# A change to a kernel

A Trainium2 kernel in Tile. Each change is traced through the code before it is run; then its result is given, and at the end why.

## The inputs

From the reference program:

~~~python
D_MODEL = 1024
BATCH = 1
SEQ = 1024
DEPTH = 1
CHUNK = 64
Q_BLOCK = 128
A_HEADS = 8
A_HEAD_DIM = 64
A_WIDTH = A_HEADS * A_HEAD_DIM
IDX_HEADS = 4
IDX_DIM = 64
TOPK_MAX = 256
REL_BUCKETS = 32
REL_MAX_DIST = 128
SSM_GROUPS = 16
SSM_GROUP_CH = 16
SSM_WIDTH = SSM_GROUPS * SSM_GROUP_CH
SSM_STATE = 64
DT_MIN = 0.001
DT_MAX = 0.1
MEM_TOKENS = 256
MEM_HEADS = 4
MEM_HEAD_DIM = 64
MEM_WIDTH = MEM_HEADS * MEM_HEAD_DIM
N_BRANCHES = 3
FFN_DIM = 2816
NORM_EPS = 1e-6
IN_SPLITS = (A_WIDTH, A_HEAD_DIM, A_HEAD_DIM, IDX_HEADS * IDX_DIM, IDX_DIM, IDX_HEADS,
             SSM_WIDTH, MEM_WIDTH, N_BRANCHES * D_MODEL)
W_IN_COLS = (A_WIDTH + 2 * A_HEAD_DIM + IDX_HEADS * IDX_DIM + IDX_DIM + IDX_HEADS
             + SSM_WIDTH + MEM_WIDTH + N_BRANCHES * D_MODEL)
kernel_name = 'hybrid_dsa_s5_memory_macaron_block'
~~~

The reference program's inputs, by name, type and shape:

~~~text
x: float32 [1, 1024, 1024]
mem: float32 [1, 256, 1024]
ffn1_norm: float32 [1, 1024]
ffn1_w_in: float32 [1, 1024, 5632]
ffn1_w_out: float32 [1, 2816, 1024]
mix_norm: float32 [1, 1024]
w_in: float32 [1, 1024, 4548]
a_q_gain: float32 [1, 64]
a_k_gain: float32 [1, 64]
rel_bias: float32 [32, 8]
w_o_a: float32 [1, 512, 1024]
ssm_lambda_re: float32 [1, 16, 64]
ssm_lambda_im: float32 [1, 16, 64]
ssm_log_dt: float32 [1, 16]
ssm_b_re: float32 [1, 16, 64, 16]
ssm_b_im: float32 [1, 16, 64, 16]
ssm_c_re: float32 [1, 16, 16, 64]
ssm_c_im: float32 [1, 16, 16, 64]
ssm_d: float32 [1, 256]
w_glu: float32 [1, 256, 2048]
mem_norm: float32 [1, 1024]
w_mem_kv: float32 [1, 1024, 512]
m_q_gain: float32 [1, 64]
m_k_gain: float32 [1, 64]
w_o_m: float32 [1, 256, 1024]
w_out: float32 [1, 1024, 1024]
ffn2_norm: float32 [1, 1024]
ffn2_w_in: float32 [1, 1024, 5632]
ffn2_w_out: float32 [1, 2816, 1024]
final_norm: float32 [1, 1024]
~~~

## The kernel

This version passes the check below. Parts that the changes do not touch are left out, as marked.

~~~python
from contextlib import ExitStack, contextmanager
import concourse.bass as bass
import concourse.tile as tile
from concourse import mybir
from concourse._compat import with_exitstack
F32 = mybir.dt.float32
F16 = mybir.dt.float16
BF = mybir.dt.bfloat16
I32 = mybir.dt.int32
AF = mybir.ActivationFunctionType
OP = mybir.AluOpType
AX = mybir.AxisListType
PSUM = bass.MemoryType.PSUM
DRAM = bass.MemoryType.DRAM
P = 128
S = 1024
# ... lines 17 to 23 left out
INV_MUL = 2.0 ** 50
PI = 3.1415925
TWO_PI = (6.28125, 0.0019350051879882812, 3.019915981956753e-07)
LOG2E = 1.4426950408889634
LN2_HI, LN2_LO = 0.693359375, -2.12194440054690581e-4
# ... lines 29 to 38 stand in the diff
           (259, 260, 20), (260, 261, 21), (261, 262, 22), (262, 263, 23), (263, 267, 24), (267, 271, 25),
           (271, 278, 26), (278, 287, 27), (287, 301, 28), (301, 319, 29), (319, 346, 30), (346, 384, 31)]
def sp(ap):
    return ap.rearrange("p (a t) -> p a t", a=2)
class Engine:
# ... lines 44 to 53 left out
class Model:
    ENGINES = ("tensor", "vector", "scalar", "gpsimd", "sync")
    GRAIN = 2048
    def __init__(self, nc):
        self.nc = nc
        self.t = {n: 0.0 for n in self.ENGINES}
        self.dma, self.end = 0.0, 0.0
        self.wrote, self.used, self.last, self.slots, self.ring, self.free = {}, {}, {}, {}, {}, set()
        for n in self.ENGINES:
            setattr(self, n, Engine(self, n, getattr(nc, n)))
    def tile(self, t, bufs):
        ring = self.slots.setdefault(t.tensor.slot_key(), [])
        ring.append(t.tensor.name)
        if len(ring) > bufs:
            self.ring[t.tensor.name] = self.last.get(ring[-bufs - 1], 0.0)
        return t
    def grains(self, ap):
# ... lines 71 to 74 left out
        lo = (ap.offset % row if row else ap.offset) * size
        hi = lo + sum((c - 1) * st for st, c in list(ap.ap)[1:]) * size
        return [(n, g) for g in range(lo // self.GRAIN, hi // self.GRAIN + 1)]
# ... lines 78 to 91 left out
    def count(self, e, op, aps, acc):
        out, ins = aps[0], [a for a in aps[1:] if a is not acc]
        outs = [out] if acc is None else [out, acc]
        at = max([self.t[e]] + [self.ring.get(a.tensor.name, 0.0) for a in outs])
# ... lines 96 to 98 left out
        for a in outs:
            for g in self.grains(a):
                at = max([at] + [x for f, x in self.used.get(g, {}).items() if f != e])
        if op == "dma_start":
            self.t[e] = at + 0.06
            self.dma = max(self.dma, at) + 128 * max(out.free_size(), ins[0].free_size()) * 4 / 320e3
            end, e = self.dma + 2.2, "dma"
        else:
            end = self.t[e] = at + self.cost(e, op, out, ins) + (0.093 if acc is not None and e == "scalar" else 0.0)
            end += 0.12
        for a in outs:
            for g in self.grains(a):
                self.wrote[g] = max(self.wrote.get(g, 0.0), end)
        for a in outs + ins:
            for g in self.grains(a):
                self.used.setdefault(g, {})[e] = end
            n = a.tensor.name
            self.last[n] = max(self.last.get(n, 0.0), end)
        if out.space != bass.MemoryType.DRAM:
            self.end = max(self.end, end)
class Sched:
# ... lines 120 to 126 left out
    def add(self, gen, prio):
        self.threads.append([prio, self.t, None, gen])
# ... lines 129 to 136 left out
    def step(self, th):
        m = self.model
        th[1], th[2] = self.t, None
        m.end = self.t
# ... lines 141 to 145 left out
        for f in self.fired:
            self.ev[f] = m.end
        self.fired = []
        th[1] = self.t
        if then == "dep":
            th[1] = m.end
# ... lines 152 to 170 left out
class Seg:
    def __init__(self, parts, nk, cols, rows=None, mul=1.0, base=None):
        self.parts, self.nk, self.cols, self.rows, self.mul, self.base = parts, nk, cols, rows, mul, base
        self.n = nk * cols
class WBlock:
# ... lines 176 to 178 left out
        self.stage, self.at = 0, 0.0
    def rows_ready(self):
        return all(g.rows is None or g.rows.done for g in self.segs)
# ... lines 182 to 192 left out
    def sumsq(self):
        kb, nc = self.kb, self.kb.nc
        for g in self.segs:
            g.ss = kb.small.tile([P, 3], F32, name="wss", tag="wss", bufs=8)
            if g.rows is not None:
                g.rq = kb.small.tile([P, g.nk], F32, name="wrq", tag="wrq", bufs=4)
                for k in range(g.nk):
                    nc.scalar.activation(kb.junk(g.cols), g.w[:, k], AF.Square, accum_out=g.rq[:, k:k + 1])
                g.nss = 1
            else:
                g.nss = 0
                for c0 in range(0, g.n, S):
                    c1 = min(g.n, c0 + S)
                    nc.scalar.activation(kb.junk(c1 - c0), g.f[:, c0:c1], AF.Square, accum_out=g.ss[:, g.nss:g.nss + 1])
                    g.nss += 1
    def scale(self):
        kb, nc = self.kb, self.kb.nc
        for g in self.segs:
            if g.rows is not None:
                j = kb.small.tile([P, g.nk], F32, name="wj", tag="wj", bufs=2)
                nc.vector.scalar_tensor_tensor(j, g.rq, 1.0, g.rows.inv2, op0=OP.mult, op1=OP.mult,
                                               accum_out=g.ss[:, 0:1])
            t = kb.small.tile([P, 3], F32, name="wsc", tag="wsc", bufs=10)
# ... lines 216 to 221 left out
            if g.rows is not None:
                g.sc = kb.small.tile([P, g.nk], F32, name="wrs", tag="wrs", bufs=4)
                nc.vector.tensor_scalar(g.sc, g.rows.inv, g.s, None, op0=OP.mult)
        self.inv = self.segs[0].inv
    def split(self):
        kb, nc = self.kb, self.kb.nc
        hl = nc.tile(kb.whl.tile([P, 2 * self.n], F16, name="wh", tag="wh"), 3)
# ... lines 229 to 251 left out
class Stream:
    def __init__(self, sched):
        self.sched, self.blocks, self.seen, self.pos = sched, [], -1, {}
    def add(self, blocks):
        for b in blocks:
            self.pos[id(b)] = len(self.blocks)
            self.blocks.append(b)
# ... lines 259 to 265 left out
    def end(w):
# ... lines 267 to 289 left out
        nc.scalar.activation(view(kb.junk(S)), src, AF.Square, accum_out=t[:, 0:1])
# ... lines 291 to 298 left out
class Builder:
    def __init__(self, ctx, tc):
        self.ctx, self.tc, self.nc = ctx, tc, Model(tc.nc)
        en = ctx.enter_context
        self.const = en(tc.tile_pool(name="const", bufs=1))
        self.small = en(tc.tile_pool(name="small", bufs=2))
# ... lines 305 to 307 left out
        self.ps = None
        self.dram = en(tc.tile_pool(name="dram", bufs=1, space=DRAM))
        self.sched = Sched(self.nc)
# ... lines 311 to 316 left out
        self.ident = self.const.tile([P, P], F32, name="ident")
        nc.vector.tensor_scalar(self.ident, io, 0.0, None, op0=OP.is_equal)
# ... lines 319 to 322 left out
    def junk(self, n):
        return self.small.tile([P, S], F16, name="junk", tag="junk", bufs=1)[:, 0:n]
    @contextmanager
    def psum(self, name, mm, ms, lg=0, ao=0):
        with self.tc.tile_pool(name=name, bufs=1, space=PSUM) as self.ps:
# ... lines 328 to 334 left out
    def ms(self):
        return self.bank("ms")
    def t2(self, name):
        return self.nc.tile(self.tmp.tile([P, HT], F32, name=name, tag="t2", bufs=4), 4)
# ... lines 339 to 385 left out
        pt = self.ms()
# ... lines 387 to 392 left out
        pt = self.ms()
# ... lines 394 to 460 left out
        pt = self.ms()
# ... lines 462 to 473 left out
    def norm_split(self, xa, half, ss, gi, name):
# ... lines 475 to 480 left out
        for k in range(ND):
            hs = self.t2("hs")
# ... lines 483 to 485 left out
            nc.scalar.activation(o[:, 0], hs, AF.Copy)
            nc.vector.tensor_tensor(o[:, 1], hs, o[:, 0], op=OP.subtract)
            if k == 1:
                self.sched.fire(f"h{name}.{half}")
            yield None
    def square_add(self, ss, x, first):
# ... lines 492 to 494 left out
        else:
            sq = self.t2("sq")
            nc.scalar.activation(sp(sq), x, AF.Square)
            nc.vector.tensor_tensor(ss, ss, sq, op=OP.add)
    def matmul3(self, out, w, x, nk, swap=False, ks=None):
        nc = self.nc
        for k in range(nk) if ks is None else ks:
            for i, (a, b) in enumerate(((0, 0), (1, 0), (0, 1)) if swap else ((0, 0), (0, 1), (1, 0))):
                nc.tensor.matmul(out, w(a, k), x(b, k), start=k == 0 and i == 0, stop=k == nk - 1 and i == 2)
# ... lines 504 to 516 left out
    def ffn_in(self, name, pool, a, rows, xa, before=None):
# ... lines 518 to 520 left out
        for i, (f, half) in enumerate(self.head_order(NF)):
# ... lines 522 to 526 left out
            for j, out in ((0, g), (1, u)):
                for k0 in range(0, ND, 4):
                    self.matmul3(out, lambda i, k: w.hl[:, i, k, j * P:(j + 1) * P],
                                 lambda i, k: hv[:, k, i, half * HT:(half + 1) * HT], ND, ks=range(k0, k0 + 4))
                    if j * 4 + k0 < 8:
                        yield None
            self.stream.end(w)
# ... lines 534 to 537 left out
            si = self.t2("si")
            nc.scalar.activation(si, g, AF.Silu, scale=w.inv)
# ... lines 540 to 543 left out
    def out_stage(self, blocks, rows, new_xo, xd_in, per, m, done):
# ... lines 545 to 551 left out
        for i, (d, half) in enumerate(order):
# ... lines 553 to 558 left out
            for k0, k1 in zip(cuts, cuts[1:]):
                self.matmul3(acc, lambda i, k: w.hl[:, i, k, c:c + P], rows.x(half), nk, ks=range(k0, k1))
                if k1 < nk:
                    yield None
            self.stream.end(w)
            if i + 1 < len(order):
                x_in(*order[i + 1])
            yield from done(d, half, acc, w, xo.pop((d, half)), (k1 - k0) * 0.648)
    def keep_x(self, name, xa, ss, xd_out):
        nc = self.nc
        def done(d, half, acc, w, xo, pe):
# ... lines 570 to 572 left out
            if d == ND - 1:
                self.sched.fire(f"x{name}.{half}")
            yield None
        return done
    def bias_strip(self, rel_bias, pool):
# ... lines 578 to 587 left out
        pt = self.ms()
        nc.tensor.transpose(pt[0:8, 0:32], r, self.ident[:32, :32])
        rb = pool.tile([8, 32], F32, name="rb")
        nc.vector.tensor_copy(rb, pt[0:8, 0:32])
        for lo, hi, b in BUCKETS:
            nc.vector.tensor_scalar(row[:, lo:hi], row[:, lo:hi], rb[:, b:b + 1], rb[:, 15:16],
                                    op0=OP.add, op1=OP.subtract)
        br = self.dram.tile([8, 384], F32, name="brow")
# ... lines 596 to 600 left out
        self.strip = self.dram.tile([P, 8, 256], F32, name="strip")
        for h in range(0, 8, 2):
            pt = self.ms()
            nc.tensor.matmul(pt, flip, up[:, h:h + 2].rearrange("p h n -> p (h n)"), start=True, stop=True)
            o = self.t2("ro")
            nc.scalar.activation(o, pt, AF.Copy, scale=self.ca[:, 0:1])
            nc.gpsimd.dma_start(self.strip[:, h:h + 2].rearrange("p h n -> p (h n)"), o)
            yield None
    def cross_pow2(self, ss, n, t):
        nc = self.nc
        pt = self.ms()
# ... lines 612 to 614 left out
    def key_parts(self, pool, k, n, out, scale=None):
        nc = self.nc
        kh = pool.tile([P, n, 2, 2, 64], F16, name="kh", tag="kh")
        for j in range(2):
            if scale is None:
                nc.scalar.activation(kh[:, :, 0, j], k, AF.Copy)
                nc.vector.tensor_tensor(kh[:, :, 1, j], k, kh[:, :, 0, j], op=OP.subtract)
            else:
                nc.scalar.activation(kh[:, :, 0, j], k, AF.Copy, scale=scale)
                nc.vector.scalar_tensor_tensor(kh[:, :, 1, j], k, scale, kh[:, :, 0, j], op0=OP.mult, op1=OP.subtract)
        yield "dep"
        for j in range(2):
            pt = self.bank("ms", F16)
# ... lines 628 to 633 left out
            nc.scalar.activation(o, src, AF.Copy)
            yield None
    def mem_kv(self, pool, mem, w):
# ... lines 637 to 641 left out
        ss = self.small.tile([P, 2], F32, name="mss", bufs=1)
        y = self.small.tile([P, 2], F32, name="msy", bufs=1)
# ... lines 644 to 652 left out
        for k in range(0, ND, 2):
            pt = self.ms()
            for j in range(2):
                for i in range(2):
                    nc.tensor.transpose(pt[:, (2 * j + i) * P:(2 * j + i + 1) * P],
                                        t[:, i, (k + j) * P:(k + j + 1) * P], self.ident)
            for j in range(2):
                nc.scalar.activation(mT[:, k + j], pt[:, j * 256:(j + 1) * 256], AF.Copy,
                                     scale=self.gcol[:, 4, k + j:k + j + 1])
            yield None
        nc.gpsimd.dma_start(wt[1], w[:, 256:512].rearrange("(k p) c -> p k c", p=P))
        yield "dep"
        kt = pool.tile([P, 2, 4, 64], F32, name="mkt")
# ... lines 666 to 672 stand in the diff
                for k in range(ND):
                    nc.tensor.matmul(pt[:, 0:256], mT[:, k, i * P:(i + 1) * P], wt[j][:, k], start=k == 0, stop=k == ND - 1)
                o = kt[:, i].rearrange("p h d -> p (h d)") if j == 0 else mv[:, i]
                nc.scalar.activation(o, pt[:, 0:256], AF.Copy)
                yield None
            if j == 0:
                sq = pool.tile([P, 8, 64], F32, name="msq")
                k8 = kt.rearrange("p i h d -> p (i h) d")
                self.head_norm(k8, 8, sq)
                nc.vector.tensor_tensor(k8, k8, self.ggm[:, None, :].to_broadcast([P, 8, 64]), op=OP.mult)
# ... lines 683 to 694 stand in the diff
        NQ, C = 8, 16
        tile_ = lambda n, sh: pool.tile(sh, F32, name="p" + n)
        rows, ldt, d_t = tile_("rows", [16, P]), tile_("ldt", [8, 2]), tile_("d", [16, 16])
        bs = [tile_(f"b{i}", [P, NQ, C]) for i in range(2)]
        cs_in = [tile_(f"ci{i}", [P, P]) for i in range(2)]
# ... lines 700 to 708 left out
    def s5_params(self, pool):
        nc = self.nc
        NQ, L, C = 8, 8, 16
        dr = lambda n, sh: self.dram.tile(sh, F32, name="s5" + n)
# ... lines 713 to 727 left out
        pt = self.ms()
        nc.tensor.transpose(pt[:, 0:16], rows, self.ident[:16, :16])
        nc.tensor.transpose(pt[:, 16:24], dt8.rearrange("q r p -> q (r p)"), self.ident[:8, :8])
# ... lines 731 to 733 left out
        pt = self.ms()
        for i in range(2):
            nc.tensor.transpose(pt[:, i * P:(i + 1) * P], cs_in[i], self.ident)
        nc.tensor.transpose(pt[0:16, 2 * P:2 * P + 16], d_t, self.ident[:16, :16])
# ... lines 738 to 757 left out
        nc.scalar.activation(cth, th, AF.Sin, scale=0.5)
# ... lines 759 to 784 left out
        nc.vector.tensor_tensor(f1, f1, u, op=OP.subtract)
# ... lines 786 to 800 left out
        for q in range(0, NQ, 2):
            pt = self.ms()
            for j in range(2):
                for i in range(2):
                    nc.tensor.transpose(pt[:, (2 * j + i) * P:(2 * j + i + 1) * P], big[i][:, q + j], self.ident)
            o = self.t2("bo")
            nc.scalar.activation(o, pt, AF.Copy)
# ... lines 808 to 811 left out
        for r in range(2):
            rs = slice(r * 64, (r + 1) * 64)
            pt = self.ms()
# ... lines 815 to 820 left out
        nc.vector.tensor_tensor(dd, self.ident[:16, None, :16].to_broadcast([16, 16, C]),
# ... lines 822 to 902 left out
        for k0 in range(0, ND, 4):
# ... lines 904 to 911 left out
        for k0 in range(0, ND, 4):
# ... lines 913 to 944 left out
    def idx_side(self, pool, w):
        nc = self.nc
        qT = pool.tile([P, 8, 4, P], F16, name="qiT")
        kT = pool.tile([P, 2, S], F16, name="kiT")
# ... lines 949 to 994 left out
    def topk_act(self):
# ... lines 996 to 1000 left out
        hi, lo, e = tile_("hi"), tile_("lo"), tile_("e")
# ... lines 1002 to 1005 left out
        for k in [None] + list(range(30, -1, -1)):
            for i, b in enumerate(blocks):
                if k is None:
                    yield f"score{b}"
                nc.scalar.activation(self.junk(P * (b + 1)), self.wk[b], AF.Sign, bias=tf[:, i:i + 1], scale=-1.0,
# ... lines 1011 to 1016 left out
        nc.vector.tensor_copy(hi, d)
        nc.vector.tensor_scalar(d, thr, 65535, None, op0=OP.bitwise_and)
        nc.vector.tensor_copy(lo, d)
        nc.vector.tensor_scalar(e, hi, 32768.0, 2.0, op0=OP.is_ge, op1=OP.mult)
        nc.vector.scalar_tensor_tensor(lo, lo, -1.0, e, op0=OP.add, op1=OP.add)
        nc.vector.tensor_scalar(e, lo, 0.0, None, op0=OP.is_lt)
        nc.vector.scalar_tensor_tensor(e, lo, 65536.0, e, op0=OP.is_ge, op1=OP.subtract)
        nc.vector.tensor_tensor(hi, hi, e, op=OP.add)
        nc.vector.scalar_tensor_tensor(lo, e, -65536.0, lo, op0=OP.mult, op1=OP.add)
        nc.vector.tensor_copy(d, hi)
        nc.vector.tensor_scalar(d, d, 16, None, op0=OP.logical_shift_left)
        nc.vector.tensor_copy(low, lo)
# ... lines 1029 to 1066 left out
    def topk_mask(self, b, t):
# ... lines 1068 to 1070 left out
        n = self.small.tile([P, 1], F32, name="ngt", tag="ngt", bufs=2)
# ... lines 1072 to 1083 left out
        nc.vector.tensor_scalar(self.masks[b], eq, 0.0, NEG, op0=OP.is_equal, op1=OP.mult)
        self.sched.fire(f"mask{b}")
        yield "dve"
    def s5_main(self, w, hv):
        nc = self.nc
        h5 = hv.rearrange("p k j (n s) -> p k j s n", s=8)
        for j in range(8):
            o = yield from self.tok_unit(w, 256, lambda i, k: h5[:, k, i, j])
            nc.scalar.activation(self.us[:, :, 7 - j], o[:, 0:256].rearrange("p (g c) -> p g c", c=16), AF.Copy,
                                 scale=w.inv)
            if j == 7:
                self.sched.fire("u")
            yield None
    def s5_side(self, pool, rows):
# ... lines 1098 to 1105 left out
        for e in range(2):
            for f in range(2):
# ... lines 1108 to 1111 left out
                t = tabs.pop(e4)
                four = lambda i0: t[:, i0 * P:(i0 + 4) * P].rearrange("p (q i n) -> p q i n", q=2, i=2)
                bat, tb, ca = four(0), four(4), four(14)
                cf, T = t[:, 8 * P:10 * P], t[:, 10 * P:14 * P].rearrange("p (g n) -> p g n", g=4)
                ut = t4("ut", 4, P)
                pt = self.ms()
                for g in range(4):
                    nc.tensor.transpose(pt[:, g * P:(g + 1) * P], us[:, g].rearrange("p j c -> p (j c)"), self.ident)
                nc.scalar.activation(ut.rearrange("p g n -> p (g n)"), pt, AF.Copy)
# ... lines 1121 to 1144 left out
                for r, pt in enumerate(pts):
                    for q in range(2):
                        nc.tensor.matmul(pt[:, q], ut[:, 2 * q + r], T[:, 2 * q + r], start=q == 0, stop=False)
# ... lines 1148 to 1159 left out
                nc.scalar.activation(g1, g1, AF.Tanh, scale=GELU_B)
# ... lines 1161 to 1164 left out
                nc.scalar.activation(ys, v4(g1), AF.Copy)
                yield "dep"
            yt = t4("yt", S)
            yv = yt.rearrange("p (n s) -> p s n", s=8)
            for i0 in range(0, 8, 4):
                pt = self.ms()
                for i in range(4):
                    for f in range(2):
                        ys = self.us[:, 8 * e + 4 * f:8 * e + 4 * f + 4].rearrange("p g j c -> p (g j c)")
                        nc.tensor.matmul(pt[64 * f:64 * f + 64, i * P:(i + 1) * P], ys[:, (i0 + i) * 64:(i0 + i + 1) * 64],
                                         self.ident, start=True, stop=True)
                nc.scalar.activation(yv[:, i0:i0 + 4], pt.rearrange("p (s n) -> p s n", s=4), AF.Copy)
# ... lines 1177 to 1179 left out
        self.sched.fire("y")
    def heads_main(self, w, hv, nh, name, v=None):
        nc = self.nc
        for half in range(2):
            self.hq.append((name, half))
            if nh > 1 and len([a for a in self.hq if a[0] != "kv"]) > 2:
                a = [a for a in self.hq if a[0] != "kv"][-3]
                yield "n{}.{}".format(*a)
            x = self.hp.tile([P, 4 * nh, 64], F32, name="hx", tag=f"hx{nh}", bufs=2)
            self.hx[name, half] = x
            for i in range(4):
                t = 4 * half + i
                o = yield from self.tok_unit(w, P if v is not None else 256, lambda j, k: hv[:, k, j, t * P:(t + 1) * P])
                nc.scalar.activation(x[:, i * nh:(i + 1) * nh].rearrange("p h d -> p (h d)"), o[:, 0:nh * 64],
                                     AF.Copy, scale=w.inv)
                if v is not None:
                    nc.scalar.activation(v[:, t], o[:, 64:P], AF.Copy, scale=w.inv)
                    nc.scalar.activation(self.junk(64), v[:, t], AF.Square, accum_out=self.vss[:, t:t + 1])
# ... lines 1198 to 1204 stand in the diff
            x = self.hx.pop(("kv", half))
            self.head_norm(x, 4, self.hp.tile([P, 4, 64], F32, name="ksq", tag="ksq"))
            nc.vector.tensor_tensor(x, x, self.gga[:, None, :].to_broadcast([P, 4, 64]), op=OP.mult)
            yield "dep"
# ... lines 1209 to 1214 stand in the diff
            for half in range(2):
                yield f"{name}.{half}"
                x = self.hx.pop((name, half))
                xh = self.hp.tile([P, 16, 2, 64], F16, name="xh", tag="xh", bufs=2)
                self.head_norm(x, 16, xh.rearrange("p n j d -> p (n j d)").bitcast(F32).rearrange("p (n d) -> p n d", d=64))
                yield "dep"
                nc.scalar.activation(xh[:, :, 0], x, AF.Copy)
                nc.vector.tensor_tensor(xh[:, :, 1], x, xh[:, :, 0], op=OP.subtract)
                self.sched.fire(f"n{name}.{half}")
                yield "dep"
# ... lines 1225 to 1234 stand in the diff
                                op=OP.mult)
        nc.scalar.activation(oh[:, 0], on, AF.Copy)
        nc.vector.tensor_tensor(oh[:, 1], on, oh[:, 0], op=OP.subtract)
        return oh
    def out_turn(self, oh, dst):
        nc = self.nc
        n = oh.shape[2]
        pt = self.bank("ms", F16)
        for j in range(n // 2):
            for i in range(2):
                nc.tensor.transpose(pt[:, (2 * j + i) * P:(2 * j + i + 1) * P],
                                    oh[:, i, 2 * j:2 * j + 2].rearrange("p h d -> p (h d)"), self.ident_h)
        nc.scalar.activation(dst.rearrange("p a n -> p (a n)"), pt[:, 0:n * P], AF.Copy)
# ... lines 1248 to 1254 stand in the diff
        def logits(t):
            sm = self.small.tile([P, 2, 4], F32, name="msm", tag="msm", bufs=6)
            pe = nc.tile(pool.tile([P, 4, 256], F32, name="mp", tag="mp", bufs=3), 3)
            for j in range(2):
# ... lines 1259 to 1264 left out
                for r in range(2):
                    h = 2 * j + r
                    nc.vector.tensor_scalar(pe[:, h], lg[:, r * 256:(r + 1) * 256], 1.0, UNDER, op0=OP.mult, op1=OP.max,
                                            accum_out=sm[:, 0, h:h + 1])
                hs = slice(2 * j, 2 * j + 2)
                nc.vector.tensor_scalar(sm[:, 0, hs], sm[:, 0, hs], self.cm[:, 2:3], None, op0=OP.mult)
                for r in range(2):
                    h = 2 * j + r
                    nc.scalar.activation(pe[:, h], pe[:, h], AF.Exp, bias=sm[:, 0, h:h + 1],
                                         scale=self.cm[:, 1:2], accum_out=sm[:, 1, h:h + 1])
# ... lines 1275 to 1297 stand in the diff
        self.sched.fire("om")
        yield None
    def attention(self, pool, qT, kT, v):
        nc = self.nc
        strip = pool.tile([P, 8, 256], F32, name="strip")
        nc.gpsimd.dma_start(strip, self.strip)
# ... lines 1304 to 1309 stand in the diff
            W = P * (b + 1)
# ... lines 1311 to 1320 stand in the diff
                    pieces.append((e0 + 256, 0, min(512, W) - 256))
                if W > 512:
                    pieces.append((512, 256, W - 512))
                for e, k0, m in pieces:
# ... lines 1325 to 1327 left out
                    for p in range(2):
                        nc.tensor.matmul(o, qT[:, b, h], kT[:, p, k0:k0 + m], start=p == 0, stop=False)
                    if b >= 2:
                        nc.tensor.matmul(o, self.ident_b, self.masks[b][:, k0:k0 + m], start=False, stop=True)
                    else:
                        nc.tensor.matmul(o[:, m - P:m], self.ident_b, self.diag_mask, start=False, stop=True)
                for c, (e, k0, m) in enumerate(pieces):
                    src, dst, mx = lg[e // HT][:, e % HT:e % HT + m], pe[:, e:e + m], sm[:, c:c + 1]
                    if c == 0:
                        nc.vector.tensor_tensor_reduce(dst, src, strip[:, h, 256 - m:256], 1.0, UNDER, op0=OP.add,
                                                       op1=OP.max, accum_out=mx)
                    else:
                        nc.vector.tensor_scalar(dst, src, 1.0, UNDER, op0=OP.mult, op1=OP.max, accum_out=mx)
                if c == 0:
                    nc.vector.tensor_scalar(sm[:, 3:4], sm[:, 0:1], self.ca[:, 2:3], None, op0=OP.mult)
                else:
                    if c == 2:
                        nc.vector.tensor_tensor(sm[:, 0:1], sm[:, 0:1], sm[:, 1:2], op=OP.max)
                    nc.vector.tensor_scalar(sm[:, 3:4], sm[:, 0:1], sm[:, c:c + 1], self.ca[:, 2:3], op0=OP.max, op1=OP.mult)
                nc.scalar.activation(pe[:, e0:e0 + W], pe[:, e0:e0 + W], AF.Exp, bias=sm[:, 3:4], scale=self.ca[:, 1:2],
                                     accum_out=zs[b][:, h:h + 1])
            st[i] = pe
        def turn(i):
# ... lines 1351 to 1367 stand in the diff
            if heads[0] == 0:
# ... lines 1369 to 1378 stand in the diff
                self.out_turn(oh, qT[:, b])
                if b == ATT_ORDER[3]:
                    self.sched.fire("oa.0")
        masks = lambda i: f"mask{units[i][0]}" if units[i][0] >= 2 and units[i][1][0] == 0 else None
        yield from self.in_turn(len(units), logits, turn, mix, out, masks)
        self.sched.fire("oa.1")
        yield None
    def in_turn(self, n, logits, turn, mix, out, need=None):
        t = self.nc.t
        read, end, turned, mixed = {}, {}, {}, {}
        for i in range(n + 4):
            if i < n:
                if need is not None and need(i) is not None:
                    yield need(i)
# ... lines 1393 to 1404 stand in the diff
                yield turned[i - 3]
                mix(i - 3)
            yield None
    def mixer_blocks(self, w_in, w_glu, w_o_a, w_o_m, w_out, gi):
        base = self.ginv[:, gi:gi + 1]
        col = lambda c0, c1, uses, mul=1.0: WBlock(self, [Seg([(0, w_in[:, c0:c1])], ND, c1 - c0, mul=mul, base=base)], uses)
        w = dict(qi=WBlock(self, [Seg([(0, w_in[:, 640:964])], ND, 324, base=base)], 8),
                 kv=col(512, 640, 8), qa=[col(0, 256, 8), col(256, 512, 8)], u=col(964, 1220, 8), qm=col(1220, 1476, 8),
                 g0=[col(1476 + 256 * i, 1476 + 256 * (i + 1), 4, 0.5) for i in range(4)])
        w["y"], w["m"] = Rows(self, 2, "y"), Rows(self, ND, "m")
        w["go"] = [WBlock(self, [Seg([(0, w_glu[:, 256 * i:256 * (i + 1)]), (256, w_glu[:, D + 256 * i:D + 256 * (i + 1)])],
                                     2, HT, w["y"], mul=0.25),
                                 Seg([(0, w_o_m[:, 256 * i:256 * (i + 1)])], 2, 256, base=self.mvs[:, 2:3])], 4)
# ... lines 1418 to 1421 left out
        w["oa"] = [WBlock(self, [Seg([(0, w_o_a[:, HT * i:HT * (i + 1)])], 4, HT, base=self.vs[:, 2:3])], 8)
# ... lines 1423 to 1425 left out
        order = [w["qi"], w["kv"]] + w["qa"] + [w["qm"]] + w["g0"] + [w["u"]] + w["g12"][:4] + w["go"][:2]
# ... lines 1427 to 1429 left out
    def mixer(self, w, xa, ss, xd_in, xd_out):
        nc, tc, sched = self.nc, self.tc, self.sched
        hv = self.hview(xa)
        en = ExitStack()
        mx = self.mx = en.enter_context(tc.tile_pool(name="mx", bufs=1))
        qS = mx.tile([P, 8, 8, P], F16, name="qS")
        kS = mx.tile([P, 2, S], F16, name="kS")
        v = mx.tile([P, 8, 64], F32, name="v")
        qmS = mx.tile([P, 8, 4, P], F16, name="qmS")
        self.masks, self.wk = {}, {b: mx.tile([P, P * (b + 1)], F32, name=f"wk{b}") for b in range(2, 8)}
        self.pick, self.rank = mx.tile([P, S], F16, name="pick"), mx.tile([P, S], F16, name="rank")
# ... lines 1441 to 1446 left out
        nc.gpsimd.memset(self.diag_mask[0:64, 64:P], NEG)
# ... lines 1448 to 1450 left out
        md = self.dram.tile([ND, 2, P, HT], F32, name="md")
        gd = self.dram.tile([3, ND, 2, P, HT], F32, name="gd")
        def side():
            with tc.tile_pool(name="ix", bufs=1) as pool:
                self.kf = pool.tile([P, 8, 64], F32, name="kf")
                yield from self.idx_side(pool, w["qi"])
            yield "qm"
            hx.close()
            with tc.tile_pool(name="ma", bufs=1) as pool:
                yield from self.mem_attention(pool, qmS)
            w["y"].pool = yx.enter_context(tc.tile_pool(name="yr", bufs=1))
            with tc.tile_pool(name="s5", bufs=1) as pool:
                self.us = pool.tile([P, 16, 8, 16], F32, name="us")
                sched.fire("us")
                yield from self.s5_side(pool, w["y"])
            w["tl"] = yx.enter_context(tc.tile_pool(name="tl", bufs=1))
            sched.fire("tl")
            yield None
            with tc.tile_pool(name="at", bufs=1) as pool:
                yield from self.attention(pool, qS, kS, v)
# ... lines 1471 to 1477 stand in the diff
        yield from self.heads_main(w["kv"], hv, 1, "kv", v)
        for j in range(2):
            yield from self.heads_main(w["qa"][j], hv, 4, f"qa{j}")
        yield from self.heads_main(w["qm"], hv, 4, "qm")
        def gate(b, c, j, d):
            for half in range(2):
                p = yield from self.feat_unit(b, c, hv, half)
                t = self.t2("gt")
                nc.scalar.activation(t, p, AF.Tanh, scale=b.inv)
# ... lines 1487 to 1497 left out
        tl = {}
        def g_in(n):
            if n < 8:
                tl[n] = [w["tl"].tile([P, HT], F32, name="tl", tag=f"tl{j}", bufs=2) for j in range(2)]
# ... lines 1502 to 1504 left out
        for d in range(ND):
# ... lines 1506 to 1508 left out
            def mm12(o, j, half):
                for k0 in range(0, ND, 4):
                    self.matmul3(o, lambda i, k: g12.hl[:, i, k, j * P:(j + 1) * P],
                                 lambda i, k: hv[:, k, i, half * HT:(half + 1) * HT], ND, ks=range(k0, k0 + 4))
                    if k0 == 0:
                        yield None
            for half in range(2):
# ... lines 1516 to 1519 left out
                sb, po = self.t2("sb"), self.t2("po")
                nc.scalar.activation(sb, gb, AF.Tanh, scale=glu.inv)
                nc.vector.scalar_tensor_tensor(sb, sb, 1.0, ga, op0=OP.add, op1=OP.mult)
                yield None
                if d < 4:
                    t1, t2 = tl.pop(2 * d + half)
                    g_in(2 * d + half + 1)
                else:
                    t1, t2 = self.t2("t1"), self.t2("t2")
# ... lines 1529 to 1531 left out
                    nc.scalar.activation(t1, p1, AF.Tanh, scale=g12.inv)
# ... lines 1533 to 1537 left out
                self.stream.end(go)
                nc.scalar.activation(po, pm, AF.Copy, scale=wo.inv)
                if d >= 4:
# ... lines 1541 to 1543 left out
                    self.stream.end(g12)
                    nc.scalar.activation(t2, p2, AF.Tanh, scale=g12.inv)
                nc.vector.scalar_tensor_tensor(po, t2, 1.0, po, op0=OP.add, op1=OP.mult)
# ... lines 1547 to 1564 left out
        for n in range(2 * ND):
# ... lines 1566 to 1572 left out
            self.stream.end(b)
            t0, mt = ml.pop((d, half)), ml[d]
# ... lines 1575 to 1580 left out
        for h in range(2):
            sched.add(self.norm_split(xa, h, ss, 2, "3"), 0)
        yield from self.out_stage(w["out"], w["m"], new_xo, xd_in, 2, 4, self.keep_x("3", xa, ss, xd_out))
        en.close()
    def final(self, xa, ss, gb, out):
        nc = self.nc
        xt = xa.rearrange("p k a h t -> p (k a h t)").rearrange("p (i n) -> p i n", i=S // P)
        late = []
        def turn(d, half, xn):
            pt = self.bank("lg")
            for i in range(4):
                nc.tensor.transpose(pt[:, i * P:(i + 1) * P], xn[:, i * P:(i + 1) * P], self.ident)
            nc.scalar.activation(xt[:, 4 * half:4 * half + 4, d * P:(d + 1) * P], pt.rearrange("p (i n) -> p i n", i=4), AF.Copy)
            if d == ND - 1:
                pt = self.ms()
                for i in range(4):
                    nc.tensor.matmul(pt[:, i:i + 1], ss[half][:, i * P:(i + 1) * P], self.ones[:, 0:1], start=True, stop=True)
                v = self.small.tile([P, 4], F32, name="nv", tag="nv", bufs=2)
                y = self.small.tile([P, 4], F32, name="ny", tag="ny", bufs=2)
# ... lines 1600 to 1605 left out
        def done(d, half, acc, w, xo, pe):
            if late:
                turn(*late.pop())
            xn = self.t2("xn")
# ... lines 1610 to 1613 left out
        def rest():
            turn(*late.pop())
        return done, rest
@with_exitstack
def tile_hybrid_block(ctx, tc, x, mem, ffn1_norm, ffn1_w_in, ffn1_w_out, mix_norm, w_in, a_q_gain, a_k_gain, rel_bias,
# ... lines 1619 to 1623 left out
    nc, const, sched, stream = kb.nc, kb.const, kb.sched, kb.stream
# ... lines 1625 to 1628 left out
    xd = [kb.dram.tile([ND, 2, P, HT], F32, name=f"xd{i}") for i in range(3)]
    for n in ("vs", "mvs"):
# ... lines 1631 to 1642 left out
    st = ExitStack()
    pa = st.enter_context(tc.tile_pool(name="g1", bufs=1))
    g1.pool = pa
    def setup():
        with tc.tile_pool(name="ld", bufs=1) as pool:
            yield from kb.load_x(x[0], xa, xd[0], pool)
        with tc.tile_pool(name="si", bufs=1) as pool:
            kb.s5_load(pool, ssm_lambda_re[0], ssm_lambda_im[0], ssm_log_dt[0], ssm_b_re[0], ssm_b_im[0], ssm_c_re[0],
                       ssm_c_im[0], ssm_d[0])
            with tc.tile_pool(name="sv", bufs=1) as pool:
                yield from kb.mem_kv(pool, mem[0], w_mem_kv[0])
            with tc.tile_pool(name="su", bufs=1) as pool:
                yield from kb.bias_strip(rel_bias, pool)
            with tc.tile_pool(name="sw", bufs=1) as pool:
                yield from kb.s5_params(pool)
        sched.fire("setup")
        yield None
    def before(f):
        if f == 12 and g1.pool is pa:
            yield "setup"
            g1.pool = st.enter_context(tc.tile_pool(name="g2", bufs=1))
    def main():
        yield from kb.ffn_in("1", pa, a1, g1, xa, before)
        for h in range(2):
            sched.add(kb.norm_split(xa, h, ss, 1, "2"), 0)
# ... lines 1668 to 1671 left out
        with tc.tile_pool(name="g3", bufs=1) as pool:
# ... lines 1673 to 1708 left out
~~~

## The check

Each version is built for the chip and then run in the instruction-level simulator with its race detector on. The run must end, and the outputs must be finite and agree with the reference within bounds. A version can fail by a data race, a semaphore race, a deadlock, NaN or inf, wrong values, a read of memory that it has not written, or a refusal by the build. The simulator fills memory that was never written with NaN and refuses most reads of bytes that still belong to an earlier tile. Tile gives a tile its slot at its first write; tiles of one tag take their slots in the order in which the code first writes them, while other ready work may be reordered; a deadlock over slots is found when the kernel is built.

## Change 1, to the kernel above

~~~diff
--- before.py
+++ after.py
@@ -29,10 +29,11 @@
 MAGIC = 12582912.0
 EXP_C = (1.0 / 5040, 1.0 / 720, 1.0 / 120, 1.0 / 24, 1.0 / 6, 0.5, 1.0)
 GELU_A, GELU_B = 0.044715, 0.7978845608028654
+LAG = 0.12
 TOPK, TOPK_ORDER = 256, (2, 3, 4, 7, 6, 5)
 TOPK_ACT, TOPK_DVE = (7, 6, 5), (2, 3, 4)
 ATT_ORDER = (0, 1, 2, 3, 4, 5, 6, 7)
-UNSEEN, NEG, UNDER = -1e30, -(2.0 ** 100), -3e38
+UNSEEN, NEG, UNDER, P_SCALE = -1e30, -(2.0 ** 100), -3e38, 1024.0
 BUCKETS = [(165, 192, 14), (192, 210, 13), (210, 224, 12), (224, 233, 11), (233, 240, 10), (240, 244, 9),
            (244, 248, 8), (248, 249, 7), (249, 250, 6), (250, 251, 5), (251, 252, 4), (252, 253, 3),
            (253, 254, 2), (254, 255, 1), (255, 256, 0), (256, 257, 17), (257, 258, 18), (258, 259, 19),
@@ -666,7 +667,7 @@
         mk = pool.tile([P, 2, 4, 2, P], F16, name="mkp")
         mv = pool.tile([P, 2, 256], F32, name="mvp")
         self.mk = self.dram.tile([P, 2, 4, 2, P], F16, name="mk")
-        self.mv = self.dram.tile([P, 2, 256], F32, name="mv")
+        self.mv = self.dram.tile([P, 2, 2, 256], F16, name="mv")
         for j in range(2):
             for i in range(2):
                 pt = self.ms()
@@ -683,12 +684,15 @@
                 yield "dep"
                 yield from self.key_parts(pool, k8, 8, lambda p: mk[:, p].rearrange("p h i n -> p i h n"))
                 nc.gpsimd.dma_start(self.mk, mk)
-        nc.gpsimd.dma_start(self.mv, mv)
         sv = self.small.tile([P, 1], F32, name="msv", bufs=1)
         nc.scalar.activation(self.junk(HT), mv.rearrange("p i c -> p (i c)"), AF.Square, accum_out=sv)
         yield "dep"
         self.cross_pow2(sv, 1, self.mvs)
         nc.vector.tensor_scalar(self.mvs[:, 2:3], self.mvs[:, 0:1], INV_MUL, None, op0=OP.mult)
+        mvp = kt.rearrange("p i h d -> p (i h d)").bitcast(F16).rearrange("p (j i c) -> p j i c", j=2, i=2)
+        nc.scalar.activation(mvp[:, 0], mv, AF.Copy, scale=self.mvs[:, 1:2])
+        nc.vector.scalar_tensor_tensor(mvp[:, 1], mv, self.mvs[:, 1:2], mvp[:, 0], op0=OP.mult, op1=OP.subtract)
+        nc.gpsimd.dma_start(self.mv, mvp)
         yield None
     def s5_load(self, pool, lam_re, lam_im, log_dt, b_re, b_im, c_re, c_im, d):
         nc = self.nc
@@ -1198,7 +1202,7 @@
                 if i == 3:
                     self.sched.fire(f"{name}.{half}")
                 yield None
-    def heads_side(self, kT, outs):
+    def heads_side(self, kT, v, outs):
         nc = self.nc
         for half in range(2):
             yield f"kv.{half}"
@@ -1209,6 +1213,11 @@
             yield from self.key_parts(self.hp, x, 4, lambda p: kT[:, p, half * HT:(half + 1) * HT])
         self.cross_pow2(self.vss, 8, self.vs)
         nc.vector.tensor_scalar(self.vs[:, 2:3], self.vs[:, 0:1], INV_MUL, None, op0=OP.mult)
+        t = self.t2("vp").bitcast(F16)
+        tv = t.rearrange("p (t j d) -> p t j d", t=8, j=2)
+        nc.scalar.activation(tv[:, :, 0], v, AF.Copy, scale=self.vs[:, 1:2])
+        nc.vector.scalar_tensor_tensor(tv[:, :, 1], v, self.vs[:, 1:2], tv[:, :, 0], op0=OP.mult, op1=OP.subtract)
+        nc.vector.tensor_copy(v.rearrange("p t d -> p (t d)").bitcast(F16), t)
         self.sched.fire("kv")
         yield "qt"
         for name, out in outs:
@@ -1225,10 +1234,21 @@
                 yield from self.query_turn(xh, lambda i: out(half, i // 4))
             self.sched.fire(name)
             yield None
-    def out_parts(self, pool, o, nh, z, scale):
-        nc = self.nc
+    def prob_turn(self, pT, p, cols):
+        nc = self.nc
+        for k0 in range(0, len(cols), 4):
+            k1 = min(k0 + 4, len(cols))
+            pt = self.ms()
+            for k in range(k0, k1):
+                nc.tensor.transpose(pt[:, (k - k0) * P:(k - k0 + 1) * P], p[:, cols[k]:cols[k] + P], self.ident)
+            hi, lo = (pT[:, j, k0:k1].rearrange("p k n -> p (k n)") for j in range(2))
+            pt = pt[:, 0:(k1 - k0) * P]
+            nc.scalar.activation(hi, pt, AF.Copy, scale=P_SCALE)
+            nc.vector.scalar_tensor_tensor(lo, pt, P_SCALE, hi, op0=OP.mult, op1=OP.subtract)
+    def out_parts(self, pool, o, nh, z):
+        nc = self.nc
+        nc.vector.tensor_scalar(z, z, P_SCALE, None, op0=OP.mult)
         nc.vector.reciprocal(z, z)
-        nc.vector.tensor_scalar(z, z, scale, None, op0=OP.mult)
         on = self.t2("on")[:, 0:nh * 64].rearrange("p (h d) -> p h d", h=nh)
         oh = pool.tile([P, 2, nh, 64], F16, name="oh", tag="oh")
         nc.vector.tensor_tensor(on, o.rearrange("p (h d) -> p h d", h=nh), z[:, :, None].to_broadcast([P, nh, 64]),
@@ -1248,7 +1268,7 @@
     def mem_attention(self, pool, qT):
         nc = self.nc
         mk = pool.tile([P, 2, 4, 2, P], F16, name="mk")
-        mv = pool.tile([P, 2, 256], F32, name="mv")
+        mv = pool.tile([P, 2, 2, 256], F16, name="mv")
         nc.sync.dma_start(mk, self.mk)
         nc.sync.dma_start(mv, self.mv)
         st = {}
@@ -1275,23 +1295,16 @@
             st[t] = pe, sm
         def turn(t):
             pe, sm = st[t]
-            pT = pool.tile([P, 4, 2, P], F32, name="mpT", tag="mpT", bufs=2)
-            for j in range(2):
-                pt = self.ms()
-                for r in range(2):
-                    for i in range(2):
-                        nc.tensor.transpose(pt[:, (2 * r + i) * P:(2 * r + i + 1) * P],
-                                            pe[:, 2 * j + r, i * P:(i + 1) * P], self.ident)
-                nc.scalar.activation(pT[:, 2 * j:2 * j + 2].rearrange("p h i n -> p (h i n)"), pt, AF.Copy)
+            pT = pool.tile([P, 2, 8, P], F16, name="mpT", tag="mpT", bufs=2)
+            self.prob_turn(pT, pe.rearrange("p h n -> p (h n)"), range(0, S, P))
             st[t] = pT, sm
         def mix(t):
             pT, sm = st[t]
             o = self.bank("ao")[:, 0:256]
             for h in range(4):
-                for i in range(2):
-                    nc.tensor.matmul(o[:, h * 64:(h + 1) * 64], pT[:, h, i], mv[:, i, h * 64:(h + 1) * 64],
-                                     start=i == 0, stop=i == 1)
-            st[t] = self.out_parts(pool, o, 4, sm[:, 1], self.mvs[:, 1:2])
+                self.matmul3(o[:, h * 64:(h + 1) * 64], lambda a, i: pT[:, a, 2 * h + i],
+                             lambda a, i: mv[:, a, i, h * 64:(h + 1) * 64], 2)
+            st[t] = self.out_parts(pool, o, 4, sm[:, 1])
         def out(t):
             self.out_turn(st.pop(t), qT[:, t])
         yield from self.in_turn(S // P, logits, turn, mix, out)
@@ -1304,6 +1317,7 @@
         for e in ("kv", "qa0", "qa1"):
             yield e
         st, zs = {}, {}
+        vp = v.rearrange("p t d -> p (t d)").bitcast(F16).rearrange("p (t j d) -> p t j d", t=8, j=2)
         units = [(b, range(h, h + n)) for b in ATT_ORDER for n in (8 // (b + 1) if b != 2 else 2,) for h in range(0, 8, n)]
         def logits(i):
             b, heads = units[i]
@@ -1311,10 +1325,10 @@
             n = min(W, 256)
             pe = nc.tile(pool.tile([P, S], F32, name="pe", tag="pe", bufs=3), 3)
             if heads[0] == 0:
-                zs[b] = self.small.tile([P, 8], F32, name="zs", tag="zs", bufs=2)
+                zs[b] = self.small.tile([P, 8], F32, name="zs", tag="zs", bufs=4)
             lg = {}
             for j, h in enumerate(heads):
-                sm = self.small.tile([P, 4], F32, name="asm", tag="asm", bufs=16)
+                sm = self.small.tile([P, 4], F32, name="asm", tag="asm", bufs=20)
                 e0 = j * W if b != 2 else j * HT
                 pieces = [(e0, W - n, n)]
                 if W > 256:
@@ -1351,17 +1365,12 @@
             b, heads = units[i]
             pe, W = st.pop(i), P * (b + 1)
             n = min(W, 256)
-            pT = st[i, "T"] = pool.tile([P, 8, P], F32, name="pT", tag="pT", bufs=2)
+            pT = st[i, "T"] = pool.tile([P, 2, 8, P], F16, name="pT", tag="pT", bufs=2)
             cols = []
             for j in range(len(heads)):
                 e0 = j * W if b != 2 else j * HT
                 cols += [e0 + (n - P * (b + 1 - k) if k > b - 2 else 256 + k * P) for k in range(b + 1)]
-            for k0 in range(0, len(cols), 4):
-                k1 = min(k0 + 4, len(cols))
-                pt = self.ms()
-                for k in range(k0, k1):
-                    nc.tensor.transpose(pt[:, (k - k0) * P:(k - k0 + 1) * P], pe[:, cols[k]:cols[k] + P], self.ident)
-                nc.scalar.activation(pT[:, k0:k1].rearrange("p k n -> p (k n)"), pt[:, 0:(k1 - k0) * P], AF.Copy)
+            self.prob_turn(pT, pe, cols)
         def mix(i):
             b, heads = units[i]
             pT = st.pop((i, "T"))
@@ -1369,10 +1378,9 @@
                 st["o"] = self.bank("ao")
             o = st["o"]
             for j, h in enumerate(heads):
-                for k in range(b + 1):
-                    nc.tensor.matmul(o[:, h * 64:(h + 1) * 64], pT[:, j * (b + 1) + k], v[:, k], start=k == 0, stop=k == b)
+                self.matmul3(o[:, h * 64:(h + 1) * 64], lambda a, k: pT[:, a, j * (b + 1) + k], lambda a, k: vp[:, k, a], b + 1)
             if h == 7:
-                st["oh"] = b, self.out_parts(pool, o, 8, zs.pop(b), self.vs[:, 1:2])
+                st["oh"] = b, self.out_parts(pool, o, 8, zs.pop(b))
         def out(i):
             if "oh" in st:
                 b, oh = st.pop("oh")
@@ -1393,12 +1401,12 @@
                 if i:
                     yield read[i - 1]
                 logits(i)
-                read[i], end[i] = t["vector"] + 0.12, t["scalar"] + 0.12
+                read[i], end[i] = t["vector"] + LAG, t["scalar"] + LAG
                 yield None
             if 0 <= i - 2 < n:
                 yield end[i - 2]
                 turn(i - 2)
-                turned[i - 2] = t["scalar"] + 0.12
+                turned[i - 2] = max(t["scalar"], t["vector"]) + LAG
             if 0 <= i - 4 < n:
                 out(i - 4)
             if 0 <= i - 3 < n:
@@ -1471,7 +1479,7 @@
         sched.add(side(), 1)
         qa_out = lambda j: lambda half, i: qS[:, 4 * half + i:4 * half + i + 2, 4 * j:4 * j + 4]
         qm_out = lambda half, i: qmS[:, 4 * half + i:4 * half + i + 2]
-        sched.add(self.heads_side(kS, [("qa0", qa_out(0)), ("qa1", qa_out(1)), ("qm", qm_out)]), 2)
+        sched.add(self.heads_side(kS, v, [("qa0", qa_out(0)), ("qa1", qa_out(1)), ("qm", qm_out)]), 2)
         sched.add(self.topk_act(), 0.9)
         sched.add(self.topk_dve(), 0.95)
         yield from self.idx_main(w["qi"], hv)
~~~

### Trace

1. Hunks in order.
   - Constants `LAG = 0.12` and `P_SCALE = 1024.0` are added.
   - `mem_kv`: DRAM `self.mv` becomes F16 `[P, 2, 2, 256]`. The early store goes, and a high/low split is written over `kt` and stored.
   - `heads_side` takes `v`, splits it in a `t2` tile and copies the parts back over `v`.
   - `prob_turn` is new: an `ms` bank is read by ScalarE and VectorE into an F16 `pT`.
   - `out_parts` multiplies `z` by 1024 and drops its `scale`.
   - `mem_attention`: F16 `mv`, F16 `mpT`, `matmul3`.
   - `attention`: view `vp`, `zs` bufs 2 to 4, `asm` 16 to 20, F16 `pT`, `matmul3`.
   - `in_turn`: `turned` also takes the vector time. The mixer passes `v`.

2. Does the split of `mv` fit in `kt`? `kt` is `[P,2,4,64]` F32: 512 words, 2048 bytes, or 1024 halves. The view `(j i c)` with j=2, i=2 gives c=256. `mvp[:, 0]` is then `[P,2,256]`, the shape of `mv`, and its two halves fill 2048 bytes. DRAM `self.mv` and the loaded tile both hold 2*2*256 halves. Types and shapes match across both DMAs, so no cast is asked of the sync queue.

3. Is `kt` still needed when it is overwritten? Its last readers are in `key_parts`: `nc.scalar.activation(kh[:, :, 0, j], k, ...)` and the subtract for j=0,1. They are issued in the j == 0 branch, before the split. The view is of the same tensor, so the write-after-read is a tracked dependency. The later `self.mk` store reads `mk`, not `kt`. The removed early store carried no wait for anything else, and `mv` itself is not overwritten. The new store reads `kt` inside the pool, whose release depends on that access. Closed.

4. Who writes `self.mvs[:, 1:2]` before the split? `self.cross_pow2(sv, 1, self.mvs)` stands two statements earlier. Its body is partly left out, but the old `out_parts` call used the same column as multiplier, and `mvs[:, 2:3]` comes from column 0. Moving the factor from the output to the values is valid only if it is equal in every partition: values have key tokens on partitions, outputs have queries. The weight blocks use column 2 as base of an inverse that is applied to products with output features on partitions, which demands the same uniformity. The sum goes through a PSUM tile from `self.ms()`. This is consistent with one factor for all partitions.

5. `heads_side` sizes. `t2` is `[P, HT]` F32, and HT is 512 (two halves of S = 1024), so 1024 halves. `(t j d)` with t=8, j=2 gives d=64. `tv[:, :, 0]` is `[P,8,64]`, as is `v`. The high part takes halves t*128..t*128+63 and the low part t*128+64..t*128+127, so every half is written before `tensor_copy` reads `t`. `v` holds 8*64*4 = 2048 bytes, exactly 1024 halves.

6. Is F32 `v` still being written or read when it is replaced? `heads_main` writes `v[:, t]`, squares it into `vss[:, t:t + 1]`, and fires `kv.half` at i == 3. For half 0 that covers t=0..3, for half 1 t=4..7. `heads_side` yields on both before `cross_pow2(self.vss, 8, self.vs)`, so code order is writes, squares, split, overwrite. Within the split, VectorE reads F32 `v` in the subtract and the copy then writes `v`. Both touch one tensor, and the copy also depends on `t`. The engine DRAIN alone would not protect this, as the Trainium skill's VectorE page warns about dependent operations, but Tile generates the semaphore for the tracked dependency. The only printed consumer of `v` is `attention`, which yields `kv`, fired after the copy. Closed.

7. Can the extra `t2` tile block its ring of four? It is first written by the high-part activation and last read by the copy, with no yield between. Its inputs, `v` and `vs`, need no later `t2` tile, so its own release depends on nothing behind it. Other holders at this stage are partly in left-out lines; the printed ones (`hs`, `gt`) do not need `kv`. No cycle is visible.

8. `prob_turn` in the memory case: `cols` = 0,128,...,896. k0=0 transposes columns 0..511 into 512 fp32, one bank; k0=4 takes 512..1023. Block 2h+i starts at h*256 + i*128, matching `pT[:, a, 2 * h + i]`. In attention, unit b=0 has 8 heads and 8 columns, b=1 has 4*2=8, b=2 has 2*3=6 (second trip k0=4, k1=6, 256 columns), and b=7 has 1*8=8. Index `j*(b+1)+k` peaks at 5 for b=2 and 7 for b=7. Reads stay inside what each `turn` wrote.

9. Do ScalarE and VectorE collide on the bank? The skill's PSUM page counts even two reads at once on the same bank and quadrant. Here `lo` takes `hi` as an input, which ScalarE writes from the whole of `pt`, so VectorE starts after that activation completes. The next user of the slot waits on both accessors. The VectorE operation has one PSUM tensor, one SBUF tensor and an SBUF F16 output, which is legal, as is the F32 PSUM read by ScalarE.

10. `pT` slots: F16 `[P,2,8,P]` is 4096 bytes, as the two old F32 tiles were. At trip i of `in_turn`, `turn(i - 2)` writes one tile while `mix(i - 3)` still owes the other. Trip 2 has only tile 0, trip 3 has tiles 0 and 1, and at trip 4 tile 2 reuses tile 0 after mix(0). The last trips only drain. Two slots suffice.

11. `matmul3` groups: for nk=2 there are six matmuls, start on k=0,i=0 and stop on k=1,i=2; b=0 gives three. It contains no yield, so the lambdas use the current `h` and `j`. Each head's start clears written-bits for the whole bank, but earlier heads' groups are complete and their data stays. Head h at columns h*64 finishes before h+1 starts. Operands are F16 with F16; output is `[128,64]` fp32.

12. Arithmetic: products sum 1024·p·(s·v), and `out_parts` multiplies by 1/(1024·z), leaving s·(sum p·v)/z, the old result. Exp is biased by the row maximum, so p is at most about 1 and 1024·p fits F16. Does s·v fit? The old code converted s times the averaged values to F16, so s is a normalising factor; `cross_pow2`'s exact target is left out. High plus low keeps about 22 bits, and only low·low is dropped.

13. `zs`: units begin b0, b1, b1, b2. `logits(3)` opens the third tile before `mix(0)` consumes the first, so four slots cover three live. Twenty `asm` tiles only loosen the ring. Growth is small and the total cannot be formed. `turned` changes only a time in the issue model.

14. Forecast: no certain or likely fault remains. The riskiest access is the F16 overwrite of `v` in place, closed by `yield f"kv.{half}"` ahead of it and `fire("kv")` behind it. The residual risk is in left-out lines: the scaling target and unseen `t2` holders. The version is expected to pass.

Verdict before the run: it passes the check (chance of passing: 88 in 100).

### Result

The version passed the check.

## Why change 1 passed

A near version deadlocked:

~~~text
DeadlockException: Deadlock detected!
Tile tl_12468 (needed by I-12470, InstDMACopy from kernel.py::50) is waiting for a slot of tag 'tl0' of pool 'tl' (bufs=2); all of that tag's slots are held by tl_11994, tl_12019.
Tile zs_11511 (needed by I-11523, InstActivation from kernel.py::50) is waiting for a slot of tag 'zs' (without tag= or offset=, a tile's tag is its name) of pool 'small' (bufs=2); all of that tag's slots are held by zs_11328, zs_11417.
Tile ms_11609 (needed by I-11610, InstMatmult from kernel.py::50) is waiting for a slot of tag 'ms' (without tag= or offset=, a tile's tag is its name) of pool 'ps' (bufs=2); all of that tag's slots are held by ms_11537, ms_11544.
[cut]
~~~

From that version to this one:

~~~diff
--- before.py
+++ after.py
@@ -1326,8 +1326,8 @@
             pe = nc.tile(pool.tile([P, S], F32, name="pe", tag="pe", bufs=3), 3)
             if heads[0] == 0:
-                zs[b] = self.small.tile([P, 8], F32, name="zs", tag="zs", bufs=2)
+                zs[b] = self.small.tile([P, 8], F32, name="zs", tag="zs", bufs=4)
             lg = {}
             for j, h in enumerate(heads):
-                sm = self.small.tile([P, 4], F32, name="asm", tag="asm", bufs=16)
+                sm = self.small.tile([P, 4], F32, name="asm", tag="asm", bufs=20)
                 e0 = j * W if b != 2 else j * HT
                 pieces = [(e0, W - n, n)]
~~~

The tight place is the `zs` ring in `attention`. `in_turn` issues `logits(i)` before `mix(i - 3)`, and `zs.pop(b)` comes in the mix of a block's last unit. The units start b0, b1, b1, b2. `logits(3)` therefore opens the third tile while b0's tile waits for `mix(0)` and b1's waits for `mix(2)`. Three are live, and `bufs=4` covers them. Later block starts find only two live.

The near version has `bufs=2`. Its message has zs_11511 waiting while zs_11328 and zs_11417 hold both slots. The ids fit block 2. Counting one id per tile and per instruction, its first head needs 12 steps from `zs` to its Exp, which gives I-11523. After the second head and `pT`, `turn(1)`'s first bank falls on ms_11537. Four transposes, `hi` and `lo` then put the next on ms_11544. Those two banks are the holders named.

Why `mix(0)` did not free b0's tile is not printed, as the message is cut. The kernel before the change also had two slots and passed, with `turn` evacuating on ScalarE alone. Likely its schedule let `mix(0)` through. The three-tile lifetime comes from the code and the exhausted slots from the message. The same diff raises `asm` too, so no run isolates `zs`.

The trace in hindsight. Step 13 decided it: "logits(3) opens the third tile before `mix(0)` consumes the first, so four slots cover three live". The recount agrees. It did not ask what two slots would do, and treats the `asm` growth in one clause.

One loose count, in step 4: `cross_pow2` "stands two statements earlier". That holds up to the `mvp` view; the ScalarE activation that first reads column 1 comes three statements after it, with the `mvs[:, 2:3]` line and the view between. The order it relies on is right.

Steps 4 and 12 rested on the left-out body of `cross_pow2`, and step 7 on left-out `t2` holders. The result settles these for the check: the scale is usable and the added `t2` tile causes no deadlock in this version. It does not isolate either on a chip.

To carry over. When a pipelined loop opens a per-block tile in one stage and releases it several trips later, walk the shortest blocks first and count the live tiles when the next is first written. A slot count that passed below that number may stop passing once the stages between change engines.
